# A change to a kernel

A Trainium2 kernel in Tile for eight cores. Each change is traced through the code before it is run; then its result is given, and at the end why.

## The inputs

From the reference program:

~~~python
D_MODEL = 1024
BATCH = 1
SEQ = 256
DEPTH = 1
CHUNK = 64
N_META = 16
Q_BLOCK = 128
HEAD_DIM = 64
N_HEADS_FOX = 8
N_HEADS_SB = 8
WIDTH_FOX = N_HEADS_FOX * HEAD_DIM
WIDTH_SB = N_HEADS_SB * HEAD_DIM
D_FF = 2816
CONV_WIDTH = 3
EPS = 1e-6
SPLIT_SIZES = (WIDTH_FOX, WIDTH_FOX, WIDTH_FOX, N_HEADS_FOX,
               WIDTH_SB, WIDTH_SB, WIDTH_SB, D_MODEL, D_MODEL)
PROJ_WIDTH = sum(SPLIT_SIZES)
SPLIT_POINTS = tuple(sum(SPLIT_SIZES[:i + 1]) for i in range(len(SPLIT_SIZES) - 1))
PLE_DIM = 256
N_DIFF_HEADS = 8
DIFF_HEAD_DIM = 64
DIFF_V_DIM = 2 * DIFF_HEAD_DIM
N_RET_HEADS = 4
RET_KEY_DIM = 128
RET_VAL_DIM = 2 * RET_KEY_DIM
D_FF_2 = 4 * D_MODEL
RET_CHUNK = 128
DIFF_QK_W = N_DIFF_HEADS * 2 * DIFF_HEAD_DIM
DIFF_V_W = N_DIFF_HEADS * DIFF_V_DIM
RET_QK_W = N_RET_HEADS * RET_KEY_DIM
RET_V_W = N_RET_HEADS * RET_VAL_DIM
D_IN = sum(IN_SPLITS)
_drawn_inputs = setup_float32
def setup_float32(seed=0):
    out = dict(first_inputs(seed))
    for name, value in second_inputs(seed + 1).items():
        if name != "x":
            out[name + "_2"] = value
    return out
def setup_float32(seed=0):
    import zlib
    import numpy as np
    out = dict(_drawn_inputs(seed))
    spreads = {}
    factors = {'conv_b': 3.039,
     'g_mix_2': 5.298,
     'lam_q1_2': 200.0,
     'lam_k1_2': 5.993,
     'lam_q2_2': 40.84,
     'lam_k2_2': 23.877,
     'g_diff_sub_2': 190.3,
     'g_ret_sub_2': 37.996,
     'g_mlp_2': 13.837,
     'g_ple_2': 200.0,
     'w_ple_gate_2': 31.568,
     'p_2': 8.0,
     'w_ple_2': 8.0}
    for name, (base, spread) in spreads.items():
        noise = np.random.default_rng([zlib.crc32(name.encode()), seed]).standard_normal(out[name].shape)
        drawn = base * np.exp(spread * noise) if base else spread * noise
        out[name] = __import__('jax').numpy.asarray(drawn.astype(out[name].dtype))
    for name, factor in factors.items():
        out[name] = (out[name] * factor).astype(out[name].dtype)
    return out
def setup_inputs():
    return {k: jnp.asarray(v).astype(jnp.bfloat16) for k, v in setup_float32(0).items()}
~~~

## The kernel

This version passes the check below. Parts that the changes do not touch are left out, as marked.

~~~python
import ml_dtypes
import numpy as np
import concourse.bass as bass
from concourse import mybir
F = mybir.dt.float32
H = mybir.dt.float16
B = mybir.dt.bfloat16
ACT = mybir.ActivationFunctionType
OP = mybir.AluOpType
AX = mybir.AxisListType
ALL = ("core_a", "core_b", "hbm")
GROUPS = [list(range(8))]
EPS = 1e-6
NEG = -1e30
NT = 272
NQ = 258
Q0 = 14
NS = 256
FF = 352
DEPTH = 4
GRP = ((0, 128), (128, 128), (256, 96))
KT = ((0, 128), (128, 128), (256, 16))
TMP = {"gq": 2, "e": 3, "sp": 3, "a": 3, "g": 2, "ta": 1, "tb": 1, "u": 3, "tp": 1, "tq": 1, "ge": 2, "sq": 3, "sqr": 1, "sqh": 2, "us2": 1, "t_": 2, "pe": 3, "pTs": 3,
       "relu": 2, "ot": 2, "st": 2, "dg": 3, "hp": 4, "r": 2, "hgx": 3, "hgh": 6, "h": 2, "m": 2, "stg": 2, "w2": 1, "wff": 1, "w1": 1, "tt": 2, "rs": 2, "rg": 2, "new": 2}
def input_shard_spec():
    return {
        "w_o_fox": (None, None, ALL),
        "w_o_sb": (None, None, ALL),
        "w_down": (None, ALL, None),
        "w_branch_diff_2": (None, None, ALL),
        "w_branch_ret_2": (None, None, ALL),
        "w_ff1_2": (None, None, ALL),
        "w_ff2_2": (None, ALL, None),
    }
# ... lines 35 to 61 left out
def kernel(tc, ins, outs):
    nc = tc.nc
    V, S, G, T, DMA = nc.vector, nc.scalar, nc.gpsimd, nc.tensor, nc.sync
# ... lines 65 to 72 left out
    with tc.sbuf_pool(name="sb", bufs=1) as P, tc.psum_pool(name="ps", bufs=8) as PS, \
            tc.manual_schedule(engines={mybir.EngineType.PE, mybir.EngineType.Activation, mybir.EngineType.DVE, mybir.EngineType.SP, mybir.EngineType.Pool}):
        uid = [0]
        def sb(shape, dt, name=None, **kw):
            uid[0] += 1
            tag = "hgx" if name in ("o1g", "mg", "payg", "junk", "hgt") else "hgh" if name in ("hga", "part", "rec") else "w2" if name == "wpg" else "wff" if name in ("fing", "wout") else "w1" if name == "wout2" else name
            if tag in TMP:
                kw = dict(tag=tag, bufs=TMP[tag])
            return P.tile(shape, dt, name=f"{name or 't'}_{uid[0]}", **kw)
        def ps(dt=F):
            uid[0] += 1
            return PS.tile([128, 512 if dt == F else 1024], dt, name=f"ps_{uid[0]}", tag="ps")
        mark = sb([1, 1], F, 'mark')
        sent = []
        def exchange(items):
            with tc.collective(replica_groups=GROUPS, shared_outs=[d for d, _, _, _ in items], sems=len(items)) as cc:
                incs = []
                for sem, (d, s, kind, pat) in zip(cc.sems, items):
                    incs.append(cc.remote_dma_broadcast_einops(d, s, remote_sem=sem, sizes={"j": 8} if "j" in pat else None, **{kind: pat}))
                src = items[-1][1]
                sent[:] = [G.tensor_copy(mark[0:1, 0:1], src[0:1, 0:1, 0] if len(src.shape) == 3 else src[0:1, 0:1])]
                for sem, inc, (d, s, kind, pat) in zip(cc.sems, incs, items):
                    cc.wait_inc(sem, inc, acquire=[d])
        SLOT = "R p f -> S p R f"
        PERM = "R (a j) f -> S (R a) j f"
        A2A = "R p S f -> S p R f"
        SROW = "R p f -> S (R p) f"
        chain = []
        held = []
        def hold(x_):
            held.append(x_)
        def bulk(out_, in_):
            d = DMA.dma_start(out=out_, in_=in_)
            after = [x_.ins.name for x_ in held] + ([chain[-DEPTH].ins.name] if len(chain) >= DEPTH else [])
            for nm in after:
                tc.add_manual_dep(d.ins, nm, mybir.DependencyInfo(mybir.DependencyClass.Sync, mybir.DependencyReason.DATA), reason="load window")
            held.clear()
            chain.append(d)
# ... lines 111 to 120 left out
        S.dma_start(out=xt[16:128, 0, :], in_=x[0, 0:112, :])
        S.dma_start(out=cit[:], in_=ci_t[:, :])
        S.dma_start(out=xt[:, 1, :], in_=x[0, 112:240, :])
# ... lines 124 to 126 left out
        S.dma_start(out=rows0[:], in_=ng[0, 0, :].rearrange("(k p) -> k p", p=128))
# ... lines 128 to 137 left out
        for i, base in enumerate((3080, 4104)):
            DMA.dma_start(out=w1[:, :, 385 + i * 128:513 + i * 128], in_=win[:, :, ds(pid * 128 + base, 128)])
        idb, sbm, fxm = cit[:, 0:128], cbt[:, 0:128], cbt[:, 128:288]
        idh, utri, ucum = cht[:, 0:128], cht[:, 128:256], cht[:, 256:528]
        bf_own = sb([1, 1], B, "bf")
# ... lines 143 to 167 left out
        V.memset(ones_b[:], 1.0)
        def warm(n):
            if n:
                w_ = ps()
                for _ in range(n):
                    T.matmul(w_[:, 0:512], ones_b[:, 0:128], ones_b[:], start=True, stop=True)
        warm(8)
        S.preload_act_table_set("natural_log_exp_and_others")
        epsc = sb([128, 1], F, "epsc")
        V.memset(epsc[:], EPS)
        r0t = sb([128, 3], F, "r0t")
        V.memset(r0t[:], 1.0)
# ... lines 180 to 182 left out
        V.memset(ones_h[:], 1.0)
        mean_b = sb([128, 128], B, "mean_b")
        V.memset(mean_b[:], 1.0 / 1024)
        neg_h = sb([128, 128], H, "neg_h")
        V.memset(neg_h[:], -1.0)
# ... lines 188 to 194 left out
        ssq = sb([128, 1], F, "ssq")
        S.activation(junk[:], xt[:, 0, :], ACT.Square, accum_out=r0t[:, 0:1])
        S.activation(junk[:, 0:128], xq[:], ACT.Square, accum_out=ssq[:])
        V.scalar_tensor_tensor(junk2[:], xt[:, 1, :], 1.0, xt[:, 1, :], OP.mult, OP.mult, accum_out=r0t[:, 1:2])
        pr = ps(B)
        pts = [ps(B) for _ in range(7)]
        g0 = sb([128, 8], F, "g0")
        def xpose(t, ks):
            o, n = KT[t]
            for k in ks:
                T.transpose(pts[k][:, o:o + n], xt[0:n, t, k * 128:(k + 1) * 128], idb[0:n, 0:n])
        xpose(0, range(7))
        T.transpose(pr[:, 0:8], rows0[:], idb[0:8, 0:8])
        V.tensor_copy(g0[:], pr[:, 0:8])
        xpose(1, range(7))
# ... lines 210 to 213 left out
        def gain(k):
            if k in (1, 3, 7):
                S.activation(hg[:, k, :], pts[k][:, 0:NT], ACT.Copy, scale=g0[:, k:k + 1])
            else:
                V.tensor_scalar(hg[:, k, :], pts[k][:, 0:NT], g0[:, k:k + 1], None, OP.mult)
# ... lines 219 to 221 left out
        T.matmul(psq[0:16, 0:1], sel[:], ssq[:], start=True, stop=True)
        S.activation(r0t[:, 0:2], r0t[:, 0:2], ACT.Ln, scale=1.0 / 1024, bias=epsc[:, 0:1])
        S.activation(r0t[0:16, 2:3], psq[0:16, 0:1], ACT.Ln, scale=1.0 / 1024, bias=epsc[0:16, 0:1])
        S.activation(r0t[:], r0t[:], ACT.Exp, scale=-0.5)
        dgs = []
        for t, (o, n) in enumerate(KT):
            dg = sb([128, 128], H, "dg")
            V.tensor_scalar(dg[0:n, 0:n], idb[0:n, 0:n], r0t[0:n, t:t + 1], None, OP.mult)
            dgs.append(dg)
        def proj(dst, w, c0, n, rhs, lo, hi):
            for k in range(8):
                T.matmul(dst[0:n, 0:hi - lo], w[:, k, c0:c0 + n], rhs[:, k, lo:hi], start=k == 0, stop=k == 7)
# ... lines 234 to 236 left out
        def kproj(ks):
            for k in ks:
                T.matmul(pk[:, 0:NT], w1[:, k, 128:256], hg[:, k, :], start=k == 0, stop=k == 7)
# ... lines 240 to 258 left out
        for t, (o, n) in enumerate(KT):
            V.scalar_tensor_tensor(fcol[0:n, t:t + 1], pvs[0:n, t * 129 + 128:t * 129 + 129], r0t[0:n, t:t + 1], bff[0:n, :], OP.mult, OP.add)
        V.tensor_scalar(v1[:, 0, :], pvs[:, 0:128], r0t[:, 0:1], None, OP.mult)
        V.tensor_scalar(v1[:, 1, :], pvs[:, 129:257], r0t[:, 1:2], None, OP.mult)
        zr = ((0, 0, 128, Q0), (1, 115, 128, 1), (2, 243, 16, 1))
        zps = []
        for t, q0, n, m0 in zr:
# ... lines 266 to 268 left out
            T.matmul(z[0:n, 0:w], k1[64:128, t * 128:t * 128 + n], q1[64:128, q0:NQ], start=True, stop=False)
            T.matmul(z[0:n, 0:mw], idb[0:n, 0:n], sbm[0:n, m0:m0 + mw], start=False, stop=True)
            zps.append(z)
        fs = []
        for i in range(3):
            L = (128, 256, 272)[i]
            s_ = ps()
            T.matmul(s_[0:86, 0:L], q1[0:64, i * 86:(i + 1) * 86], k1[0:64, 0:L], start=True, stop=False, skip_group_check=True)
            c0 = Q0 + 86 * i
            T.matmul(s_[0:86, c0:L], idb[0:86, 0:86], fxm[0:86, 0:L - c0], start=False, stop=False, skip_group_check=True)
            fs.append(s_)
        es = [sb([128, NQ], F, "e") for _ in zr]
        fa = sb([128, 3], F, "fa")
        lfb = sb([128, 3, 86], H, "lfb")
        def zop(i, fn, src, **kw):
            t, q0, n, m0 = zr[i]
            S.activation(es[i][0:n, 0:NQ - q0], src[i][0:n, 0:NQ - q0], fn, **kw)
        zop(0, ACT.Abs, zps)
        S.activation(fa[:], fcol[:], ACT.Abs)
        zop(1, ACT.Abs, zps)
        S.activation(fa[:], fa[:], ACT.Exp, scale=-1.0)
        zop(2, ACT.Abs, zps)
        S.activation(fa[:], fa[:], ACT.Ln, bias=1.0)
        for fn, kw in ((ACT.Exp, dict(scale=-1.0)), (ACT.Ln, dict(bias=1.0))):
            for i in range(3):
                zop(i, fn, es, **kw)
        V.scalar_tensor_tensor(lfb[:], fcol[:, :, None].broadcast_to([128, 3, 86]), 0.0, fa[:, :, None].broadcast_to([128, 3, 86]), OP.min, OP.subtract)
        for i in range(3):
            L = (128, 256, 272)[i]
# ... lines 298 to 302 left out
        def softplus(i):
            t, q0, n, m0 = zr[i]
            sps[i] = sb([128, NQ], H, "sp")
            V.scalar_tensor_tensor(sps[i][0:n, 0:NQ - q0], zps[i][0:n, 0:NQ - q0], 0.0, es[i][0:n, 0:NQ - q0], OP.max, OP.add)
        def rowmax(i):
            L = (128, 256, 272)[i]
            mx = sb([128, 1], F, f"mx{i}")
            V.tensor_reduce(mx[0:86, :], fs[i][0:86, 0:L], AX.X, OP.max, negate=True)
            mxs.append(mx)
        rowmax(0)
# ... lines 313 to 320 left out
        def gproj(i, ks):
            for k in ks:
                T.matmul(pgs[i][:, 0:NQ], w1[:, k, 385 + i * 128:513 + i * 128], hg[:, k, Q0:NT], start=k == 0, stop=k == 7)
# ... lines 324 to 330 left out
        for i in range(3):
            L = (128, 256, 272)[i]
            pe = sb([128, NT], H, "pe")
            sm = sb([128, 1], F, f"sm{i}")
            S.activation(pe[0:86, 0:L], fs[i][0:86, 0:L], ACT.Exp, bias=mxs[i][0:86, 0:1], accum_out=sm[0:86, 0:1])
            pes.append(pe)
            sms.append(sm)
        av = [None] * 3
        for t, q0, n, m0 in reversed(zr):
            a = sb([128, NQ], H, "a")
            S.activation(a[0:n, 0:NQ - q0], zps[t][0:n, 0:NQ - q0], ACT.Exp)
            av[t] = a
        dgh = []
        def normed(i):
            dg = sb([128, 128], H, f"dgh{i}")
            V.tensor_scalar(dg[0:86, 0:86], idb[0:86, 0:86], sms[i][0:86, 0:1], None, OP.mult)
            dgh.append(dg)
        V.reciprocal(sms[0][0:86, :], sms[0][0:86, :])
        normed(0)
        V.reciprocal(sms[1][0:86, :], sms[1][0:86, :])
        V.tensor_scalar(v1[0:16, 2, :], pvs[0:16, 258:386], r0t[0:16, 2:3], None, OP.mult)
        normed(1)
        V.reciprocal(sms[2][0:86, :], sms[2][0:86, :])
        normed(2)
        pT = [ps(), ps(), ps()]
# ... lines 356 to 375 left out
        def load_up(ps_):
            for kk, h in ps_:
                bulk(wup[:, kk * 4:kk * 4 + 4, h, :], wu[:, kk * 4:kk * 4 + 4, ds(pid * FF + h * 2816, FF)])
        o1g = sb([128, 8, NQ], H, "o1g")
        exchange([(o1g[:], o1[:], "repeat", SLOT)])
        hold(sent[0])
        for kk in (3, 4, 5, 6, 7):
            bulk(wout[:, kk, :], wout_src[:, kk, :])
        def sigmoids(pss, r, n):
# ... lines 385 to 389 left out
            gg, uu = g[:, 0:c, 0:n], u_[:, 0:c, 0:n]
            V.tensor_scalar(gg, gg, -40.0, None, OP.max)
            S.activation(uu, gg, ACT.Exp, scale=-1.0)
            S.activation(uu, uu, ACT.Ln, bias=1.0)
            o_ = sb([128, c, n], F, "sg")
            S.activation(o_[:], uu, ACT.Exp, scale=-1.0)
            return [o_[:, i, :] for i in range(c)]
        pgs = [p_[:, 0:NQ] for p_ in pgs]
        sg = sigmoids(pgs, r0[:, Q0:NT], NQ)
        T.transpose(pr2[:, 0:58], rows[:], idb[0:58, 0:58])
        gc = sb([128, 58], F, "gc")
        V.tensor_copy(gc[:], pr2[:, 0:58])
        gdiff, gret = gc[:, 56:57], gc[:, 57:58]
        gpost = sb([128, 2, 8], F, "gpost")
        V.tensor_tensor(gpost[:, 0, :], gc[:, 0:8], gc[:, 8:16], OP.mult)
        V.tensor_tensor(gpost[:, 1, :], gc[:, 16:24], gc[:, 24:32], OP.mult)
        def perch(g, w=32):
            return g[:, 0:8, None].broadcast_to([128, 8, w])
        gdiff2 = sb([128, 1], F, "gdiff2")
        V.tensor_scalar(gdiff2[:], gdiff, 1.0 - (0.8 - 0.6), None, OP.mult)
        pc = ps(B)
        for h in range(2):
            for g, (o, n) in enumerate(GRP):
                T.transpose(pc[0:n, (h * 3 + g) * 4:(h * 3 + g) * 4 + 4], crow[0:4, h, o:o + n], idb[0:4, 0:4])
        cc_ = sb([128, 24], F, "cc")
        for h in range(2):
# ... lines 416 to 419 left out
        for k in range(8):
            T.transpose(po[:, k * 34:(k + 1) * 34], xs[:, k * 128:(k + 1) * 128], idb[0:34, 0:34])
        S.copy(h0.rearrange("p a f -> p (a f)"), po[:, 0:272])
        h0m = sb([128, 8, 34], F, "h0m")
        warm(4)
        py = [ps(), ps()]
        for i in range(2):
            for r in range(8):
                T.matmul(py[i][:, 0:NQ], wo[i * 64:(i + 1) * 64, r, :], o1g[i * 64:(i + 1) * 64, r, :], start=r == 0, stop=r == 7)
        def gated(n, py, sg, late=1):
# ... lines 430 to 434 left out
            m = sb([128, 8, w], H, "m")
            V.tensor_tensor(m[:, :, 0:32], ta[:, o2:n].rearrange("p (s f) -> p s f", s=8), tb[:, o2:n].rearrange("p (s f) -> p s f", s=8), OP.add)
            if o2:
                V.tensor_tensor(m[:, :, 32:w], ta[:, None, 0:o2].broadcast_to([128, 8, o2]), tb[:, None, 0:o2].broadcast_to([128, 8, o2]), OP.add)
            mg = sb([128, 8, w], H, f"mg{w}")
            exchange([(mg[:], m[:], "rearrange", A2A)])
            warm(6)
            return mg
        def mix(mg, wt, w):
            ph = [ps(), ps()]
            for mm in range(8):
                for k in range(8):
                    T.matmul(ph[mm // 4][:, (mm % 4) * w:(mm % 4 + 1) * w], wt[:, k, mm * 128:(mm + 1) * 128], mg[:, k, :], start=k == 0, stop=k == 7)
            return [p_[:, 0:4 * w] for p_ in ph]
        m1g = gated(NQ, py, sg)
        hold(sent[0])
        load_up(wup_p)
        wdn = sb([128, 3, 1024], B, "wdn")
        w2 = sb([128, 8, 1280], B, "w2")
        win2 = ins["w_in_2"][0].rearrange("(k p) c -> p k c", p=128)
        hp = pid // 2
        offs = (pid * 128, pid * 128 + 1024, hp * 128 + 3072, hp * 128 + 3584, pid * 128 + 5120,
                pid * 128 + 6144, pid * 128 + 7168, pid * 128 + 2048, hp * 256 + 4096)
        def load_w2(idx):
            for i in idx:
                w_ = 256 if i == 8 else 128
                for kk in range(2):
                    bulk(w2[:, kk * 4:kk * 4 + 4, i * 128:i * 128 + w_], win2[:, kk * 4:kk * 4 + 4, ds(offs[i], w_)])
        taps = sb([128, 4, 3, 128], B, "taps")
        for h in range(2):
            for g, (o, n) in list(enumerate(GRP))[2 - 2 * h:]:
                for j in range(3):
                    i_ = (h * 3 + g) * 4 + j
                    if j == 2:
                        S.activation(taps[0:n, h + g if h else 0, j, 0:n], idb[0:n, 0:n], ACT.Copy, scale=cc_[0:n, i_:i_ + 1])
                    else:
                        V.tensor_scalar(taps[0:n, h + g if h else 0, j, 0:n], idb[0:n, 0:n], cc_[0:n, i_:i_ + 1], None, OP.mult)
        V.tensor_tensor(h0m[:], h0[:], perch(gc[:, 8:16], 34), OP.mult)
        def tok(t):
            return t.rearrange("p a f -> p (a f)")
        def pertok(r, w=32, a=8):
            return r[:, None, :].broadcast_to([128, a, w])
        def c4(p_):
            return p_.rearrange("p (a f) -> p a f", a=4)
        HALF = (slice(0, 4), slice(4, 8))
        def rms(srcs, w=32):
            sq = sb([128, 8 * w], B, "sq")
            p_ = ps()
            for i, src in enumerate(srcs):
                S.activation(sq[:, i * 4 * w:(i + 1) * 4 * w], src, ACT.Square)
                for k in range(4 * i, 4 * i + 4):
                    T.matmul(p_[:, 0:w], mean_b[:], sq[:, k * w:(k + 1) * w], start=k == 0, stop=k == 7)
            r = sb([128, w], F, "rs")
            def fin_():
                S.activation(r[:], p_[:, 0:w], ACT.Ln, bias=epsc[:, 0:1])
                S.activation(r[:], r[:], ACT.Exp, scale=-0.5)
                return r
            return fin_
        def flat(t):
            return [tok(t[:, h_]) for h_ in HALF]
        def spread(hps, r, w):
            hs = [sb([128, 8, 4, w], H, "hga") for _ in range(2)]
            rg = sb([128, 8, w], F, "rg")
            exchange([(h_.rearrange("p r a f -> p r (a f)"), tok(hp), "repeat", SLOT) for h_, hp in zip(hs, hps)] + [(rg[:], r[:], "repeat", SLOT)])
            return (lambda k: hs[k // 4][:, :, k % 4, :]), hs, rg
        def sandwich(pms, w, g, gm, hold, holdm):
            warm(2)
            rf_ = rms(pms, w)
            ta, tb = sb([128, 8, w], F, "tt"), sb([128, 8, w], F, "tt")
            for pm, h_ in zip(pms, HALF):
                V.tensor_tensor(tb[:, h_], c4(pm), perch(gm, w)[:, h_], OP.mult)
                V.tensor_tensor(ta[:, h_], c4(pm), perch(g, w)[:, h_], OP.mult)
            r = rf_()
            hps = [sb([128, 4, w], H, "hp") for _ in range(2)]
            for h_ in HALF:
                V.tensor_tensor(tb[:, h_], tb[:, h_], pertok(r, w, 4), OP.mult)
            for hp, h_ in zip(hps, HALF):
                V.tensor_tensor(hp[:], tb[:, h_], holdm[:, h_], OP.add)
            new = sb([128, 8, w], F, "new")
            for h_ in HALF:
                V.tensor_tensor(ta[:, h_], ta[:, h_], pertok(r, w, 4), OP.mult)
            for h_ in HALF:
                V.tensor_tensor(new[:, h_], ta[:, h_], hold[:, h_], OP.add)
            warm(6)
            rn = rms(flat(new), w)()
            return (new,) + spread(hps, rn, w)
        h1, hg2, _, r2 = sandwich(mix(m1g, wout, 34), 34, gc[:, 0:8], gpost[:, 0, :], h0[:], h0m[:])
        hold(sent[0])
        warm(1)
        for kk in range(2):
            bulk(wdn[:, kk, :], ins["w_down"][0, kk * 128:kk * 128 + 128, :])
        bulk(wdn[0:96, 2, :], ins["w_down"][0, 256:352, :])
        load_w2((0, 1, 3))
        altab = sb([128, 386], B, "altab")
        bulk(altab[:], al_t[ds(pid, 1)].rearrange("a p c -> (a p) c"))
        load_w2((4, 2, 7))
        lt = sb([1, 2, 64], F, "lt")
        V.tensor_tensor(lt[:], lamr[:, 0::2, :], lamr[:, 1::2, :], OP.mult)
        ls = sb([1, 2], F, "ls")
        V.tensor_reduce(ls[:], lt[:], AX.X, OP.add)
        S.activation(ls[:], ls[:], ACT.Exp)
        lm = sb([1, 4], F, "lm")
        V.tensor_tensor(lm[:, 3:4], ls[:, 1:2], ls[:, 0:1], OP.subtract)
        V.tensor_scalar(lm[:, 3:4], lm[:, 3:4], -(0.8 - 0.6), None, OP.add)
        V.scalar_tensor_tensor(lm[:, 0:1], lm[:, 3:4], -1.0, lm[:, 3:4], OP.mult, OP.max)
        V.tensor_scalar(lm[:, 0:1], lm[:, 0:1], 1.0, None, OP.max)
        V.reciprocal(lm[:, 0:1], lm[:, 0:1])
        V.tensor_tensor(lm[:, 1:2], lm[:, 3:4], lm[:, 0:1], OP.mult)
        V.tensor_scalar(lm[:, 2:3], lm[:, 0:1], lm[:, 0:1], EPS, OP.mult, OP.mult)
        h1m = sb([128, 8, 32], F, "h1m")
        V.tensor_tensor(h1m[:], h1[:, :, 0:32], perch(gc[:, 24:32]), OP.mult)
        def down_part(pds, w, hidt, i, n, last):
            for s_ in range(8):
                T.matmul(pds[s_ // 2][:, (s_ % 2) * NS:(s_ % 2 + 1) * NS], w[0:n, i, s_ * 128:(s_ + 1) * 128], hidt[0:n, i, :], start=i == 0 and s_ % 2 == 0, stop=last, skip_group_check=True)
        last_p = []
        def down_sum(pds, dt, ident):
            parts = [sb([128, 8, 4, 32], dt, "part") for _ in range(2)]
            recs = [sb([128, 8, 128], dt, "rec") for _ in range(2)]
            for j, pd in enumerate(pds):
                dst = parts[j // 2][:, :, (j % 2) * 2:(j % 2) * 2 + 2, :].rearrange("p s a f -> p a s f")
                src = pd[:, 0:512].rearrange("p (a s f) -> p a s f", a=2, s=8)
                if j % 2:
                    last_p[:] = [S.copy(dst, src)]
                else:
                    V.tensor_copy(dst, src)
            exchange([(rec[:], part.rearrange("p s a f -> p s (a f)"), "rearrange", A2A) for rec, part in zip(recs, parts)])
            warm(6)
            ph = [ps(), ps()]
            for h in range(2):
                for r in range(8):
                    T.matmul(ph[h][:, 0:128], ident, recs[h][:, r, :], start=r == 0, stop=r == 7)
            return [p_[:, 0:128] for p_ in ph]
        wup2 = wup.rearrange("p k h c -> p k (h c)")
        hid = sb([128, 3, NS], H, "hid")
        order = [(g, h) for g in range(3) for h in range(2)]
        us, pcvs = {}, {}
        def conv_early(g, h):
            if g < 2 and h == 0:
                tp = sb([128, NS], F, "tp")
                c_ = cc_[:, (h * 3 + g) * 4:(h * 3 + g) * 4 + 4]
                tq = sb([128, NS], F, "tq")
                S.activation(tq[:], us[g, h][:, 0:NS], ACT.Copy, scale=c_[:, 0:1])
                G.tensor_scalar(tp[:], us[g, h][:, 1:1 + NS], c_[:, 1:2], None, OP.mult)
                G.tensor_tensor(tp[:], tp[:], tq[:], OP.add)
                pcvs[g, h] = tp
        def conv(g, h):
            n = GRP[g][1]
            if g < 2 and h == 0:
                pcv = pcvs[g, h]
                i_ = (h * 3 + g) * 4 + 2
                V.scalar_tensor_tensor(pcv[:], us[g, h][:, 2:2 + NS], cc_[:, i_:i_ + 1], pcv[:], OP.mult, OP.add)
            else:
                pcv = ps()
                for j in range(3):
                    T.matmul(pcv[0:n, 0:NS], taps[0:n, h + g if h else 0, j, 0:n], us[g, h][0:n, j:j + NS], start=j == 0, stop=j == 2)
                pcvs[g, h] = pcv
            if h == 1:
                ge = sb([128, NS], F, "ge")
                S.activation(ge[0:n, :], pcvs[g, 0][0:n, 0:NS], ACT.Gelu_apprx_tanh, bias=cc_[0:n, g * 4 + 3:g * 4 + 4])
                V.scalar_tensor_tensor(hid[0:n, g, :], pcv[0:n, 0:NS], cc_[0:n, (3 + g) * 4 + 3:(3 + g) * 4 + 4], ge[0:n, :], OP.add, OP.mult)
        S.preload_act_table_set("gelu_apprx_tanh_and_others")
        for i, (g, h) in enumerate(order):
            o, n = GRP[g]
            pu = ps()
            for k in range(8):
                T.matmul(pu[0:n, 0:272], wup2[:, k, h * FF + o:h * FF + o + n], hg2(k), start=k == 0, stop=k == 7)
            u = sb([128, NQ], H, "u")
            pv_ = pu[0:n, 0:272].rearrange("p (r f) -> p r f", r=8)
            V.tensor_tensor(u[0:n, 2:NQ].rearrange("p (r f) -> p r f", r=8), pv_[:, :, 0:32], r2[0:n, :, 0:32], OP.mult)
            V.tensor_tensor(u[0:n, 0:2], pv_[:, 0, 32:34], r2[0:n, 0, 32:34], OP.mult)
            us[g, h] = u
            if i == 5:
                pds = [ps() for _ in range(4)]
                down_part(pds, wdn, hid, 0, 128, False)
            if i:
                conv(*order[i - 1])
            conv_early(g, h)
        conv(*order[-1])
        S.preload_act_table_set("natural_log_exp_and_others")
        down_part(pds, wdn, hid, 1, 128, False)
        down_part(pds, wdn, hid, 2, 96, True)
        pffn = down_sum(pds, H, idh)
        hold(sent[0])
        load_w2((8,))
        detab = sb([128, 384], F, "detab")
        bulk(detab[:], de_t[ds(pid, 1)].rearrange("a p c -> (a p) c"))
        load_w2((5,))
        x1, hg3, hg3h, r3a = sandwich(pffn, 32, gc[:, 16:24], gpost[:, 1, :], h1[:, :, 0:32], h1m[:])
        r3 = tok(r3a)
        hold(sent[0])
        load_w2((6,))
        cload = {}
        for nm in ("w_branch_diff_2", "w_branch_ret_2"):
            cload[nm] = sb([128, 8, 128], B, nm)
            bulk(cload[nm][:], ins[nm][0].rearrange("(p j) c -> p j c", j=8))
        wpl = sb([128, 2, 1024], B, "wpl")
        bulk(wpl[:], ins["w_ple_2"][0].rearrange("(k p) c -> p k c", p=128))
        pt = sb([32, 256], B, "pt")
        bulk(pt[:], ins["p_2"][0, 0][ds(pid * 32, 32), :])
        wout2 = sb([128, 8, 1024], B, "wout2")
        wout2_src = ins["w_out_2"][0].rearrange("(k p) c -> p k c", p=128)
        for kk in range(8):
            bulk(wout2[:, kk, :], wout2_src[:, kk, :])
        wff = sb([128, 2, 4096], B, "wff")
        wf1 = wff[:, 0, :].rearrange("p (k c) -> p k c", k=8)
        wf1_src = ins["w_ff1_2"][0].rearrange("(k p) c -> p k c", p=128)
        wf2 = wff[:, 1, :].rearrange("p (k c) -> p k c", k=4)
        wf2_src = ins["w_ff2_2"][0].rearrange("(k p) c -> p k c", p=128)
        pl = ps()
        T.matmul(pl[:, 0:3], ones_f[0:1, :], lm[:, 0:3], start=True, stop=True)
        gretm = sb([128, 2], F, "gretm")
        V.tensor_scalar(gretm[:], altab[:, 384:386], gret, None, OP.mult)
        lamc = sb([128, 3], F, "lamc")
        V.tensor_copy(lamc[:], pl[:, 0:3])
        warm(1)
        def proj2(i):
            p_ = ps()
            for k in range(8):
                T.matmul(p_[:, 0:NS], w2[:, k, i * 128:(i + 1) * 128], hg3(k), start=k == 0, stop=k == 7)
            return p_
        qk2 = sb([128, 4, NS], H, "qk2")
        va2 = sb([128, 2, 128], B, "va2")
        vr2 = sb([128, 2, 256], H, "vr2")
        hgt = sb([128, 8, NS], H, "hgt")
        for t in range(2):
            for i in range(2):
                G.tensor_copy(hgt[:, i * 4:i * 4 + 4, t * 128:(t + 1) * 128].rearrange("p k (r f) -> p r k f", r=4), hg3h[i][:, t * 4:t * 4 + 4])
        r3t = sb([128, 2], F, "r3t")
        junk3 = sb([128, 128], F, "junk3")
        for t in range(2):
            V.scalar_tensor_tensor(junk3[:], idb, 1.0, r3[:, t * 128:(t + 1) * 128], OP.mult, OP.mult, accum_out=r3t[:, t:t + 1])
        def vproj(p_, t, c0, n, ks=range(8)):
            for k in ks:
                T.matmul(p_, hgt[:, k, t * 128:(t + 1) * 128], w2[:, k, c0:c0 + n], start=k == 0, stop=k == 7)
        pqa, pka = proj2(0), proj2(1)
        V.scalar_tensor_tensor(qk2[:, 0, :], pqa[:, 0:NS], 0.125, r3, OP.mult, OP.mult)
        V.tensor_tensor(qk2[:, 1, :], pka[:, 0:NS], r3, OP.mult)
        pva = ps()
        for t in range(2):
            vproj(pva[:, t * 128:(t + 1) * 128], t, 896, 128)
        for t in range(2):
            S.activation(va2[:, t, :], pva[:, t * 128:(t + 1) * 128], ACT.Copy, scale=r3t[:, t:t + 1])
        aT = sb([128, 2, NS], B, "aT")
        mx = sb([128, 4], F, "mx2")
        sm = sb([128, 4], F, "sm2")
        pe2 = sb([128, 4, 256], H, "pe2")
        for i in range(2):
            L = 128 * (i + 1)
            sc = []
            for c in range(2):
                s_ = ps()
                T.matmul(s_[:, 0:L], qk2[c * 64:(c + 1) * 64, 0, i * 128:(i + 1) * 128], qk2[c * 64:(c + 1) * 64, 1, 0:L], start=True, stop=False)
                sc.append(s_)
            for c in range(2):
                T.matmul(sc[c][:, 0:L], idb, altab[:, 128 * i:128 * i + L], start=False, stop=True)
            for c in range(2):
                b = 2 * i + c
                V.tensor_reduce(mx[:, b:b + 1], sc[c][:, 0:L], AX.X, OP.max, negate=True)
                S.activation(pe2[:, b, 0:L], sc[c][:, 0:L], ACT.Exp, bias=mx[:, b:b + 1], accum_out=sm[:, b:b + 1])
        pqr = proj2(2)
        V.tensor_tensor(qk2[:, 2, :], pqr[:, 0:NS], r3, OP.mult)
        pkr = proj2(3)
        dg0 = sb([128, 2, 128], B, "dg0")
        dg1 = sb([128, 2, 128], B, "dg1")
        for i in range(2):
            V.reciprocal(sm[:, 2 * i:2 * i + 2], sm[:, 2 * i:2 * i + 2])
            V.tensor_scalar(dg0[:, i, :], idb, sm[:, 2 * i:2 * i + 1], lamc[:, 0:1], OP.mult, OP.mult)
            V.tensor_scalar(dg1[:, i, :], idb, sm[:, 2 * i + 1:2 * i + 2], lamc[:, 1:2], OP.mult, OP.mult)
            if i == 0:
                V.tensor_tensor(qk2[:, 3, :], pkr[:, 0:NS], r3, OP.mult)
# ... lines 705 to 707 left out
        grc = sb([128, NS], F, "grc")
        V.tensor_scalar(grc[:], gr_[:], -40.0, None, OP.max)
        pa = ps()
        for j, (i, t) in enumerate(((0, 0), (1, 0), (1, 1))):
# ... lines 712 to 716 left out
        T.matmul(prs[:, 256:384], qk2[:, 3, 128:256], qk2[:, 2, 128:256], start=True, stop=True)
        S.activation(grc[:], grc[:], ACT.Exp, scale=-1.0)
        sT = sb([128, 384], H, "sT")
        V.tensor_tensor(sT[:], prs[:, 0:384], detab[:], OP.mult)
# ... lines 721 to 725 left out
        sqa = sb([128, NS], B, "sqr")
        S.activation(sqa[:], pya[:, 0:NS], ACT.Square)
        S.activation(grc[:], grc[:], ACT.Ln, bias=1.0)
        S.activation(grc[:], grc[:], ACT.Exp, scale=-1.0)
        V.tensor_scalar(vr2[:, 0, :], pv0[:, 0:256], r3t[:, 0:1], None, OP.mult)
        vproj(pv1[:, 0:256], 1, 1024, 256, range(4))
        T.matmul(pst[:, 0:NS], ones_b[:, 0:128], sqa[:], start=True, stop=True)
        vproj(pv1[:, 0:256], 1, 1024, 256, range(4, 8))
        ry = sb([128, NS], F, "ry")
        S.activation(ry[:], pst[:, 0:NS], ACT.Ln, scale=1.0 / 128, bias=lamc[:, 2:3])
        V.tensor_tensor(gr_[:], gr_[:], grc[:], OP.mult)
        pay = sb([128, 2, NS], H, "pay")
# ... lines 738 to 742 left out
        def half_mm(t):
            for h in range(2):
                o_ = pyr[t][:, h * 128:(h + 1) * 128]
                for j in range(t + 1):
                    T.matmul(o_, vr2[:, j, h * 128:(h + 1) * 128], sT[:, (t + j) * 128:(t + j + 1) * 128], start=j == 0, stop=j == t)
        def half_sq(t):
            sq_ = sqh[t]
            for h in range(2):
                T.matmul(prq[:, t * 128:(t + 1) * 128], ones_b[:, 0:128], sq_[:, h, :], start=h == 0, stop=h == 1)
        sqh = [sb([128, 2, 128], B, "sqh") for _ in range(2)]
        hs_ = [slice(0, 128), slice(128, 256)]
        def u_a(t):
            V.tensor_scalar(us2[:, hs_[t]], pyr[t][:, 0:128], gretm[:, 0:1], None, OP.mult)
        def u_b(t):
            V.scalar_tensor_tensor(us2[:, hs_[t]], pyr[t][:, 128:256], gretm[:, 1:2], us2[:, hs_[t]], OP.mult, OP.add)
        def u_c(t):
            V.tensor_tensor(us2[:, hs_[t]], us2[:, hs_[t]], gr_[:, hs_[t]], OP.mult)
        def square(t):
            S.activation(sqh[t].rearrange("p a b -> p (a b)"), pyr[t][:, 0:256], ACT.Square)
        half_mm(0)
        V.tensor_scalar(vr2[:, 1, :], pv1[:, 0:256], r3t[:, 1:2], None, OP.mult)
        S.activation(ry[:], ry[:], ACT.Exp, scale=-0.5)
        square(0)
        pgs = [proj2(5)[:, 0:NS]]
# ... lines 767 to 773 left out
        def g_ev(i):
            V.tensor_tensor(gqa[:, i, 0:NS], pgs[i], r3, OP.mult)
        def g_cl(i):
            V.tensor_scalar(gqa[:, i, 0:NS], gqa[:, i, 0:NS], -40.0, None, OP.max)
        def g_act(i):
            S.activation(gqu[:, i, 0:NS], gqa[:, i, 0:NS], ACT.Exp, scale=-1.0)
            S.activation(gqu[:, i, 0:NS], gqu[:, i, 0:NS], ACT.Ln, bias=1.0)
            S.activation(sg_[:, i, :], gqu[:, i, 0:NS], ACT.Exp, scale=-1.0)
        g_ev(0)
        half_sq(0)
# ... lines 784 to 788 left out
        def gproj2(ks):
            for k in ks:
                T.matmul(pg1[:, 0:NS], w2[:, k, 768:896], hg3(k), start=k == 0, stop=k == 7)
        gproj2(range(4))
        half_sq(1)
        gproj2(range(4, 8))
        pgs.append(pg1[:, 0:NS])
        u_b(1)
        u_c(1)
        S.activation(rr[:], prq[:, 0:NS], ACT.Ln, scale=1.0 / 256, bias=epsc[:, 0:1])
        S.activation(rr[:], rr[:], ACT.Exp, scale=-0.5)
        g_act(0)
        pT2 = sb([128, 2, 32], B, "pT2")
        p_ = ps(B)
        for k in range(2):
            T.transpose(p_[:, k * 32:(k + 1) * 32], pt[:, k * 128:(k + 1) * 128], idb[0:32, 0:32])
        V.tensor_copy(pT2.rearrange("p a b -> p (a b)"), p_[:, 0:64])
        V.tensor_tensor(pay[:, 1, :], rr[:], us2[:], OP.mult)
        exchange([(payg[i][:], pay[:, i, :], "repeat", PERM) for i in range(2)])
        hold(sent[0])
        for kk in range(3):
            bulk(wf1[:, kk * 2:kk * 2 + 2, :], wf1_src[:, kk * 2:kk * 2 + 2, :])
        g_ev(1)
        g_cl(1)
        g_act(1)
        sg2 = [sg_[:, i, :] for i in range(2)]
        py = [ps(), ps()]
        def branch(i, nm):
            for r in range(8):
                T.matmul(py[i][:, 0:NS], cload[nm][:, r, :], payg[i][:, r, :], start=r == 0, stop=r == 7)
        warm(2)
        branch(0, "w_branch_diff_2")
        ppl = ps()
        for m in range(8):
            for k in range(2):
                T.matmul(ppl[:, m * 32:(m + 1) * 32], wpl[:, k, m * 128:(m + 1) * 128], pT2[:, k, :], start=k == 0, stop=k == 1)
        ple = sb([128, 8, 32], F, "ple")
        V.tensor_copy(tok(ple), ppl[:, 0:NS])
        warm(1)
        branch(1, "w_branch_ret_2")
        m2g = gated(NS, py, sg2, 1)
        hold(sent[0])
        for kk in range(3, 4):
            bulk(wf1[:, kk * 2:kk * 2 + 2, :], wf1_src[:, kk * 2:kk * 2 + 2, :])
        for kk in range(2):
            bulk(wf2[:, kk, :], wf2_src[:, kk, :])
        pm2 = mix(m2g, wout2, 32)
        x2 = sb([128, 8, 32], F, "x2")
        hps = [sb([128, 4, 32], H, "hp") for _ in range(2)]
        for pm, h_ in zip(pm2, HALF):
            V.tensor_tensor(x2[:, h_], c4(pm), x1[:, h_], OP.add)
        for hp, h_ in zip(hps, HALF):
            V.tensor_tensor(hp[:], x2[:, h_], perch(gc[:, 32:40])[:, h_], OP.mult)
        warm(2)
        hg4, _, r4a = spread(hps, rms(flat(x2))(), 32)
        r4 = tok(r4a)
        hold(sent[0])
        for kk in range(2, 4):
            bulk(wf2[:, kk, :], wf2_src[:, kk, :])
        warm(4)
        hid2 = sb([128, 4, NS], B, "hid2")
        for g in range(4):
            pu = ps()
            for k in range(8):
                mm_ = T.matmul(pu[:, 0:NS], wf1[:, k, g * 128:(g + 1) * 128], hg4(k), start=k == 0, stop=k == 7)
            if g == 0:
                gate_ins = mm_
            t_ = sb([128, NS], F, "relu")
            V.scalar_tensor_tensor(t_[:], pu[:, 0:NS], 0.0, r4, OP.max, OP.mult)
            S.activation(hid2[:, g, :], t_[:], ACT.Square)
        pds = [ps() for _ in range(4)]
        for g in range(4):
            down_part(pds, wf2, hid2, g, 128, g == 3)
        wpg = sb([128, 8, 1280], B, "wpg")
        wpg_src = ins["w_ple_gate_2"][0].rearrange("(k p) c -> p k c", p=128)
        for kk in range(8):
            d = DMA.dma_start(out=wpg[:, kk, 0:1024], in_=wpg_src[:, kk, :])
            tc.add_manual_dep(d.ins, gate_ins.ins.name, mybir.DependencyInfo(mybir.DependencyClass.Sync, mybir.DependencyReason.DATA), reason="load window")
        pffn2 = down_sum(pds, B, idb)
        x3 = sb([128, 8, 32], F, "x3")
        x3g = sb([128, 8, 32], B, "x3g")
        for pm, h_ in zip(pffn2, HALF):
            V.tensor_tensor(x3[:, h_], c4(pm), x2[:, h_], OP.add)
            V.tensor_tensor(x3g[:, h_], x3[:, h_], perch(gc[:, 40:48])[:, h_], OP.mult)
        pgt = [ps(), ps()]
        def gate_mm(m, k):
            T.matmul(pgt[m // 4][:, (m % 4) * 32:(m % 4 + 1) * 32], wpg[:, k, m * 128:(m + 1) * 128], x3g[:, k, :], start=k == 0 and m % 4 == 0, stop=k == 7, skip_group_check=True)
        for k in range(3):
            for m in range(8):
                gate_mm(m, k)
        r5f = rms(flat(x3))
        for m in range(8):
            for k in range(3, 8):
                gate_mm(m, k)
        r5 = r5f()
        S.preload_act_table_set("sigmoid_and_others")
        gp = sb([128, 8, 32], F, "gp")
        x4 = sb([128, 8, 32], F, "x4")
        x4s = sb([128, 8, 32], B, "x4s")
        x4g = sb([128, 8, 32], B, "x4g")
        for i, h_ in enumerate(HALF):
            V.tensor_tensor(gp[:, h_], c4(pgt[i][:, 0:128]), pertok(r5, 32, 4), OP.mult)
        for h_ in HALF:
            S.activation(gp[:, h_], gp[:, h_], ACT.Sigmoid)
            V.tensor_tensor(gp[:, h_], gp[:, h_], ple[:, h_], OP.mult)
        S.preload_act_table_set("natural_log_exp_and_others")
        for h_ in HALF:
            V.tensor_tensor(x4[:, h_], gp[:, h_], x3[:, h_], OP.add)
        for h_ in HALF:
            V.tensor_tensor(x4s[:, h_], x4[:, h_], x4[:, h_], OP.mult)
        for h_ in HALF:
            V.tensor_tensor(x4g[:, h_], x4[:, h_], perch(gc[:, 48:56])[:, h_], OP.mult)
        warm(6)
        pfs = ps()
        pfo = [ps(B), ps(B)]
        for k in range(8):
            T.matmul(pfs[0:32, 0:1], x4s[:, k, :], mean_b[:, 0:1], start=k == 0, stop=k == 7)
        for k in range(8):
            T.transpose(pfo[k // 4][0:32, (k % 4) * 128:(k % 4 + 1) * 128], x4g[:, k, :], idb)
        rf = sb([32, 1], F, "rf")
        S.activation(rf[:], pfs[0:32, 0:1], ACT.Ln, bias=epsc[0:32, 0:1])
        S.activation(rf[:], rf[:], ACT.Exp, scale=-0.5)
        fin = sb([32, 2, 512], B, "fin")
        V.tensor_scalar(fin[:, 0, :], pfo[0][0:32, 0:512], rf[:, 0:1], None, OP.mult)
        S.activation(fin[:, 1, :], pfo[1][0:32, 0:512], ACT.Copy, scale=rf[:, 0:1])
        fing = sb([32, 2, 8, 512], B, "fing")
        exchange([(fing[:, i], fin[:, i, :], "repeat", SLOT) for i in range(2)])
        o_v = out[0].rearrange("(r p) c -> p r c", p=32)
        for i, e in enumerate((DMA, S)):
            e.dma_start(out=o_v[:, :, i * 512:(i + 1) * 512], in_=fing[:, i])
~~~

## The check

Each version is built for the chip and then run in the instruction-level simulator with its race detector on. The run must end, and the outputs must be finite and agree with the reference within bounds. A version can fail by a data race, a semaphore race, a deadlock, NaN or inf, wrong values, a read of memory that it has not written, or a refusal by the build. The simulator fills memory that was never written with NaN and refuses most reads of bytes that still belong to an earlier tile. Tile gives a tile its slot at its first write; tiles of one tag take their slots in the order in which the code first writes them, while other ready work may be reordered; a deadlock over slots is found when the kernel is built. The race detector takes semaphore waits and drains, with what follows from them, as order. Queue order serves between TensorE's matmuls and transposes, except in the row-tile case below; on another engine it does not order a compute instruction's write after an earlier compute instruction's read, whatever the distance. It also counts as data races, when nothing orders them, two engines on one PSUM bank and 32-partition quadrant, reads included; two matmuls from different row tiles of one tiling mode into one bank and quadrant; and two Pool instructions in which different Q7 cores both read or both write the same 16 partitions, the cores being counted from each operand's start partition. A wait on an engine's compute instruction covers its earlier compute instructions. Most reads of SBUF or PSUM bytes last written under another tensor's name are refused, padding included.

## Change 1, to the kernel above

~~~diff
--- before.py
+++ after.py
@@ -533,16 +533,6 @@
         ls = sb([1, 2], F, "ls")
         V.tensor_reduce(ls[:], lt[:], AX.X, OP.add)
         S.activation(ls[:], ls[:], ACT.Exp)
-        lm = sb([1, 4], F, "lm")
-        V.tensor_tensor(lm[:, 3:4], ls[:, 1:2], ls[:, 0:1], OP.subtract)
-        V.tensor_scalar(lm[:, 3:4], lm[:, 3:4], -(0.8 - 0.6), None, OP.add)
-        V.scalar_tensor_tensor(lm[:, 0:1], lm[:, 3:4], -1.0, lm[:, 3:4], OP.mult, OP.max)
-        V.tensor_scalar(lm[:, 0:1], lm[:, 0:1], 1.0, None, OP.max)
-        V.reciprocal(lm[:, 0:1], lm[:, 0:1])
-        V.tensor_tensor(lm[:, 1:2], lm[:, 3:4], lm[:, 0:1], OP.mult)
-        V.tensor_scalar(lm[:, 2:3], lm[:, 0:1], lm[:, 0:1], EPS, OP.mult, OP.mult)
-        h1m = sb([128, 8, 32], F, "h1m")
-        V.tensor_tensor(h1m[:], h1[:, :, 0:32], perch(gc[:, 24:32]), OP.mult)
         def down_part(pds, w, hidt, i, n, last):
             for s_ in range(8):
                 T.matmul(pds[s_ // 2][:, (s_ % 2) * NS:(s_ % 2 + 1) * NS], w[0:n, i, s_ * 128:(s_ + 1) * 128], hidt[0:n, i, :], start=i == 0 and s_ % 2 == 0, stop=last, skip_group_check=True)
@@ -564,6 +554,17 @@
                 for r in range(8):
                     T.matmul(ph[h][:, 0:128], ident, recs[h][:, r, :], start=r == 0, stop=r == 7)
             return [p_[:, 0:128] for p_ in ph]
+        lm = sb([1, 4], F, "lm")
+        h1m = sb([128, 8, 32], F, "h1m")
+        def lam_late():
+            V.tensor_tensor(lm[:, 3:4], ls[:, 1:2], ls[:, 0:1], OP.subtract)
+            V.tensor_scalar(lm[:, 3:4], lm[:, 3:4], -(0.8 - 0.6), None, OP.add)
+            V.scalar_tensor_tensor(lm[:, 0:1], lm[:, 3:4], -1.0, lm[:, 3:4], OP.mult, OP.max)
+            V.tensor_scalar(lm[:, 0:1], lm[:, 0:1], 1.0, None, OP.max)
+            V.reciprocal(lm[:, 0:1], lm[:, 0:1])
+            V.tensor_tensor(lm[:, 1:2], lm[:, 3:4], lm[:, 0:1], OP.mult)
+            V.tensor_scalar(lm[:, 2:3], lm[:, 0:1], lm[:, 0:1], EPS, OP.mult, OP.mult)
+            V.tensor_tensor(h1m[:], h1[:, :, 0:32], perch(gc[:, 24:32]), OP.mult)
         wup2 = wup.rearrange("p k h c -> p k (h c)")
         hid = sb([128, 3, NS], H, "hid")
         order = [(g, h) for g in range(3) for h in range(2)]
@@ -609,6 +610,8 @@
             if i:
                 conv(*order[i - 1])
             conv_early(g, h)
+            if i == 3:
+                lam_late()
         conv(*order[-1])
         S.preload_act_table_set("natural_log_exp_and_others")
         down_part(pds, wdn, hid, 1, 128, False)
@@ -881,38 +884,40 @@
             for k in range(3, 8):
                 gate_mm(m, k)
         r5 = r5f()
-        S.preload_act_table_set("sigmoid_and_others")
-        gp = sb([128, 8, 32], F, "gp")
-        x4 = sb([128, 8, 32], F, "x4")
-        x4s = sb([128, 8, 32], B, "x4s")
-        x4g = sb([128, 8, 32], B, "x4g")
+        gp = [sb([128, 4, 32], F, "gp") for _ in range(2)]
+        gu = [sb([128, 4, 32], F, "gu") for _ in range(2)]
+        x4 = [sb([128, 4, 32], F, "x4") for _ in range(2)]
+        x4s = [sb([128, 4, 32], B, "x4s") for _ in range(2)]
+        x4g = [sb([128, 4, 32], B, "x4g") for _ in range(2)]
+        for i in range(2):
+            V.tensor_tensor(gp[i][:], c4(pgt[i][:, 0:128]), pertok(r5, 32, 4), OP.mult)
+            V.tensor_scalar(gp[i][:], gp[i][:], -40.0, None, OP.max)
+        for i in range(2):
+            S.activation(gu[i][:], gp[i][:], ACT.Exp, scale=-1.0)
+            S.activation(gu[i][:], gu[i][:], ACT.Ln, bias=1.0)
+            S.activation(gp[i][:], gu[i][:], ACT.Exp, scale=-1.0)
         for i, h_ in enumerate(HALF):
-            V.tensor_tensor(gp[:, h_], c4(pgt[i][:, 0:128]), pertok(r5, 32, 4), OP.mult)
-        for h_ in HALF:
-            S.activation(gp[:, h_], gp[:, h_], ACT.Sigmoid)
-            V.tensor_tensor(gp[:, h_], gp[:, h_], ple[:, h_], OP.mult)
-        S.preload_act_table_set("natural_log_exp_and_others")
-        for h_ in HALF:
-            V.tensor_tensor(x4[:, h_], gp[:, h_], x3[:, h_], OP.add)
-        for h_ in HALF:
-            V.tensor_tensor(x4s[:, h_], x4[:, h_], x4[:, h_], OP.mult)
-        for h_ in HALF:
-            V.tensor_tensor(x4g[:, h_], x4[:, h_], perch(gc[:, 48:56])[:, h_], OP.mult)
-        warm(6)
+            V.tensor_tensor(gp[i][:], gp[i][:], ple[:, h_], OP.mult)
+            V.tensor_tensor(x4[i][:], gp[i][:], x3[:, h_], OP.add)
+            S.activation(x4s[i][:], x4[i][:], ACT.Square)
+            V.tensor_tensor(x4g[i][:], x4[i][:], perch(gc[:, 48:56])[:, h_], OP.mult)
+        warm(4)
         pfs = ps()
         pfo = [ps(B), ps(B)]
-        for k in range(8):
-            T.matmul(pfs[0:32, 0:1], x4s[:, k, :], mean_b[:, 0:1], start=k == 0, stop=k == 7)
-        for k in range(8):
-            T.transpose(pfo[k // 4][0:32, (k % 4) * 128:(k % 4 + 1) * 128], x4g[:, k, :], idb)
+        for i in range(2):
+            for k in range(4):
+                T.matmul(pfs[0:32, 0:1], x4s[i][:, k, :], mean_b[:, 0:1], start=i + k == 0, stop=i == 1 and k == 3)
+            for k in range(4):
+                T.transpose(pfo[i][0:32, k * 128:(k + 1) * 128], x4g[i][:, k, :], idb)
         rf = sb([32, 1], F, "rf")
         S.activation(rf[:], pfs[0:32, 0:1], ACT.Ln, bias=epsc[0:32, 0:1])
         S.activation(rf[:], rf[:], ACT.Exp, scale=-0.5)
-        fin = sb([32, 2, 512], B, "fin")
-        V.tensor_scalar(fin[:, 0, :], pfo[0][0:32, 0:512], rf[:, 0:1], None, OP.mult)
-        S.activation(fin[:, 1, :], pfo[1][0:32, 0:512], ACT.Copy, scale=rf[:, 0:1])
-        fing = sb([32, 2, 8, 512], B, "fing")
-        exchange([(fing[:, i], fin[:, i, :], "repeat", SLOT) for i in range(2)])
+        fin = [sb([32, 512], B, "fin") for _ in range(2)]
+        fing = [sb([32, 8, 512], B, "fing") for _ in range(2)]
+        for i in range(2):
+            V.tensor_scalar(fin[i][:, 0:288], pfo[i][0:32, 0:288], rf[:, 0:1], None, OP.mult)
+            S.activation(fin[i][:, 288:512], pfo[i][0:32, 288:512], ACT.Copy, scale=rf[:, 0:1])
+        exchange([(fg[:], f_[:], "repeat", SLOT) for fg, f_ in zip(fing, fin)])
         o_v = out[0].rearrange("(r p) c -> p r c", p=32)
         for i, e in enumerate((DMA, S)):
-            e.dma_start(out=o_v[:, :, i * 512:(i + 1) * 512], in_=fing[:, i])
+            e.dma_start(out=o_v[:, :, i * 512:(i + 1) * 512], in_=fing[i][:])
~~~

### Trace

1. The hunks, in order.
- Hunk 1 removes the seven `lm` lines and the `h1m` product from straight-line code, after `S.activation(ls[:], ls[:], ACT.Exp)`.
- Hunk 2 allocates `lm` [1,4] and `h1m` [128,8,32] after `down_sum` and wraps the same eight Vector instructions in `lam_late()`.
- Hunk 3 calls `lam_late()` at `i == 3` of the up-projection loop.
- Hunk 4 rewrites the tail. `gp`, `x4`, `x4s`, `x4g`, `fin` and `fing` become pairs of tiles and `gu` is new. Sigmoid becomes Exp/Ln/Exp and the squares move to Scalar. `pfs`/`pfo` matmuls interleave, each `pfo` bank is read by Vector and Scalar, and the last exchange uses two `fing` tiles.

2. Hunks 1 to 3: are `lm` and `h1m` written before they are read? `lam_late` runs once, at the fourth of six trips (0 to 5). `ls` is written before it by the reduce and the Exp. The first reader of `lm` is `T.matmul(pl[:, 0:3], ones_f[0:1, :], lm[:, 0:3], ...)`, after the loop. Columns 3, 0, 1 and 2 are all written inside the function, each before its own use. The first reader of `h1m` is the second `sandwich`, also after the loop.

3. Does the move keep `h1` alive too long? `h1` is a `new` tile, and `"new": 2` gives two slots. The second `sandwich` writes the second `new` tile and reads `h1[:, :, 0:32]` in any case, so the life of `h1` already reaches past the loop. The added Vector work sits between `conv_early(0..2)` and trip 4 and touches no PSUM. On the Scalar side nothing moves: the Exp on `ls` still precedes the preload of the gelu set. These hunks close.

4. Tail, gate. `gp[i]` is [128,4,32], and `c4(pgt[i][:, 0:128])` times `pertok(r5, 32, 4)` has the same shape. The clamp at -40 bounds Exp(40) at about 2.4e17. Ln(1 + that) is about 40, and Exp(-40) is finite. For a large positive gate Exp gives 0, Ln(1) gives 0 and the result is 1. Exp and Ln share `natural_log_exp_and_others`, as the Trainium skill's ScalarE page lists. That set is active since the preload after the loop, and both removed preloads bracketed only the Sigmoid. No value fault appears.

5. `x4s[i]` is a bf16 SBUF output of a Scalar Square, which is legal. The `pfs` group starts at `i + k == 0` only and stops at i=1, k=3: eight matmuls with `x4s[i][:, k, :]` as the 32-column stationary operand. Between them, four transposes go to `pfo[0]`. Does a transpose clear the bits of `pfs`? The skill's PSUM page confines the clearing to the bank written. `pfs`, `pfo[0]` and `pfo[1]` are three live tiles in separate banks, so the sum survives.

6. `fin`: Vector reads `pfo[i][0:32, 0:288]` and Scalar reads `pfo[i][0:32, 288:512]`. Both are bank × quadrant 0 of one tile, and the PSUM page counts read against read on two engines as a collision. Is anything ordering them? Dependency tracking under this framework serializes any two engines on one bank within a tensor, so a wait stands between them. It costs time, not correctness. The two writes cover 0:288 and 288:512, so all 512 columns of `fin[i]` are written before the exchange.

7. `fin`, `gp`, `gu`, `x4`, `x4s` and `x4g` are not keys of `TMP`, so each passes no tag and has its own name through `uid`. `fin` pairs total the same 2048 bytes as before. `gu` adds 2 × 512 bytes. Growth is 1 KiB and the total cannot be formed with lines left out.

8. `fing`: which tag? `sb` maps `"wff" if name in ("fing", "wout")`, and `TMP` has `"wff": 1`. So both new tiles carry tag `wff` with one slot. Before the change there was a single tile, [32, 2, 8, 512] bf16 = 16,384 bytes, the same as `wff` [128, 2, 4096]. Now there are two tiles of 8,192 bytes. The slot is still 16 KiB, sized by the largest tile of the tag, but a slot holds one tile at a time, so two 8 KiB tiles do not share it side by side.

9. Running the tag: `wout` (slot 0) is released after the first `mix`. `wff` takes it and is released after the last `down_part` with `wf2`. `fing[0]` takes it at its first write, the remote broadcast of item 0. `fing[1]` needs it at the broadcast of item 1, and so must follow the release of `fing[0]`.

10. When is `fing[0]` released? It follows its last reader, `e.dma_start(out=o_v[:, :, 0:512], in_=fing[0][:])` on SP. That DMA stands after `exchange` returns and depends on `cc.wait_inc(sem, inc, acquire=[d])` for `fing[0]`. Inside `exchange`, the first loop issues both `remote_dma_broadcast_einops` calls. The `mark` copy and both waits come only after that. Both destinations are also `shared_outs` of the one collective.

11. Could `fing[0]` be drained before broadcast 1 is issued? `tc.manual_schedule` lists all five engines, so their instructions keep code order. Broadcast 1 precedes both `wait_inc` calls, and the DMA out of `fing[0]` needs the first of them. The cycle is: broadcast 1 waits for release of `fing[0]`, which waits for the output DMA, which waits for `wait_inc` 0, which stands behind broadcast 1. Other pairs in one exchange have room: `rec`/`hga` under `hgh` with 6, `payg` under `hgx` with 3. Only `wff` has 1.

12. Weighing. The gate, `lam_late` and `pfo` reads close. The two `fing` tiles in the single `wff` slot form a cycle that no schedule avoids, and slot allocation meets it at build time, before any simulated access. The forecast is a deadlock over slots, found when the kernel is built.

Verdict before the run: it deadlocks (chance of passing: 4 in 100).

### Result

The version deadlocked.

~~~text
concourse.bass_interp.DeadlockException: Deadlock detected!
Tile fing_324_1706 (needed by I-1711, InstRemoteDMABroadcastHostgenTriggerAnt from kernel.py::88) is waiting for a slot of tag 'wff' of pool 'sb' (bufs=1); all of that tag's slots are held by fing_323_1705.
If the tiles on a line above must be live at the same time, raise bufs= for their tag or give some of them another tag.
Core 0, ins I-1712, InstRegisterAlu from kernel.py::88 deadlocked waiting for instruction I-1711, InstRemoteDMABroadcastHostgenTriggerAnt from kernel.py::88 to start in instruction I-1712
Core 0, ins I-1713, InstRemoteDMABroadcastHostgenTriggerAnt from kernel.py::91 deadlocked waiting for instruction I-1711, InstRemoteDMABroadcastHostgenTriggerAnt from kernel.py::88 to complete in instruction I-1713
Core 0, ins I-1713, InstRemoteDMABroadcastHostgenTriggerAnt from kernel.py::91 deadlocked waiting for instruction I-1712, InstRegisterAlu from kernel.py::88 to start in instruction I-1713
Core 0, ins I-1714, InstRemoteDMABroadcastHostgenTriggerAnt from kernel.py::91 deadlocked waiting for instruction I-1713, InstRemoteDMABroadcastHostgenTriggerAnt from kernel.py::91 to start in instruction I-1714
Core 0, ins I-1715, InstTensorCopy from kernel.py::93 deadlocked waiting for instruction I-1714, InstRemoteDMABroadcastHostgenTriggerAnt from kernel.py::91 to start in instruction I-1715
Core 0, ins I-1716, InstRemoteWaitInc from kernel.py::95 deadlocked waiting for instruction I-1713, InstRemoteDMABroadcastHostgenTriggerAnt from kernel.py::91 to complete in instruction I-1716
Core 0, ins I-1716, InstRemoteWaitInc from kernel.py::95 deadlocked waiting for instruction I-1715, InstTensorCopy from kernel.py::93 to start in instruction I-1716
Core 0, ins I-1716, InstRemoteWaitInc from kernel.py::95 deadlocked waiting for instruc
~~~

## Trying a fix

Steps 8 to 11 found this fault. The message names it: `fing_324_1706`, needed by I-1711 from line 88, waits for a slot of tag `wff` (bufs=1) held by `fing_323_1705`. A repair must put both destinations in one tile; a second slot would add 16 KiB.

~~~diff
--- before.py
+++ after.py
@@ -914,10 +914,10 @@
         S.activation(rf[:], rf[:], ACT.Exp, scale=-0.5)
         fin = [sb([32, 512], B, "fin") for _ in range(2)]
-        fing = [sb([32, 8, 512], B, "fing") for _ in range(2)]
+        fing = sb([32, 2, 8, 512], B, "fing")
         for i in range(2):
             V.tensor_scalar(fin[i][:, 0:288], pfo[i][0:32, 0:288], rf[:, 0:1], None, OP.mult)
             S.activation(fin[i][:, 288:512], pfo[i][0:32, 288:512], ACT.Copy, scale=rf[:, 0:1])
-        exchange([(fg[:], f_[:], "repeat", SLOT) for fg, f_ in zip(fing, fin)])
+        exchange([(fing[:, i], fin[i][:], "repeat", SLOT) for i in range(2)])
         o_v = out[0].rearrange("(r p) c -> p r c", p=32)
         for i, e in enumerate((DMA, S)):
-            e.dma_start(out=o_v[:, :, i * 512:(i + 1) * 512], in_=fing[i][:])
+            e.dma_start(out=o_v[:, :, i * 512:(i + 1) * 512], in_=fing[:, i])
~~~

One `fing` tile of 16,384 bytes takes the `wff` slot once, after the last read of `wf2`, and both broadcasts write disjoint halves of it, as in the passing kernel. The split `fin` sources stay. The remaining risks are the 1 KiB of `gu` and the tail that the build never reached: the shared `pfo` banks and the new gate. The trace closes both banks and gate, so a pass is likely. Chance of passing: 90 in 100.

The patched version passed the check.

The run confirms that one `fing` tile removes the deadlock and that the rest of change 1 passes; the patched version was not run on a chip. The patch cures the fault for the check. It gives up only the split of `fing`; the `fin` pair stays. "A repair must put both destinations in one tile" is too strong: the message also offers more `bufs=` or another tag. "The tail that the build never reached" is also wrong about the place: the gate and the `pfo` reads stand in the code before the exchange at which the build stopped. What they still lacked was the rest of the build and the run in the simulator.

## Why change 1 failed

Tiles of one tag that are live together need as many slots as there are tiles, whatever their sizes. Here `shared_outs` names both destinations of the collective, so both need a slot before its broadcasts are issued, and the first is released only after the output DMA that reads the broadcast data. Before change 1, a single `fing` tile with two slices needed only one slot.

On a chip. The build stops while the instructions are being ordered, so no program exists and nothing reaches a chip.

The trace in hindsight. The forecast of a deadlock was right. Steps 8 and 10 decided it: tag `wff`, one slot, two tiles, and both destinations in the `shared_outs` of one collective. Steps 9 and 11 name the right tag but are false about the place. They let `fing[0]` take the slot at broadcast 0 and block broadcast 1, but the message has the slot held and I-1711 blocked at kernel.py::88, before either broadcast of kernel.py::91. Step 11 also closes its cycle through the place of `wait_inc` 0 behind broadcast 1. In the message that call (I-1716) waits for broadcast 0 (I-1713) to complete as well as for I-1715, behind broadcast 1, to start, and both broadcasts stand behind the blocked I-1711; the output DMA depends on that call. The patched version keeps the late `lam_late`, the Exp/Ln gate and the two-engine reads of `pfo`, so the conclusions of steps 2 to 6 agree with its pass in the simulator. The 1 KiB of `gu`, which step 7 left open, also fits. Step 9's account of `wout` rests partly on lines left out, but the verdict does not depend on it.

To carry over. When one tile is split into several under a name that a helper maps to a shared tag, compare the number of tiles that must be live together with that tag's `bufs`, not the bytes. Check in particular whether both need their slots before the first one's last reader can run; being listed as outputs of one collective is enough for that.
